# A change to a kernel

A Trainium2 kernel in raw Bass. Each change is traced through the code before it is run; then its result is given, and at the end why.

## The inputs

From the reference program:

~~~python
D_MODEL = 1024
BATCH = 1
SEQ = 1024
DEPTH = 1
DEC_BATCH = 8
DEC_SEQ = 4
PAST_LEN = 1024
PAGE_SIZE = 128
PLE_DIM = 256
GROUP_W = D_MODEL // 4
CONV_W = 3
POOL_WINDOWS = (2, 4, 8, 16)
POOL_GW = GROUP_W // len(POOL_WINDOWS)
POOL_BUF = max(POOL_WINDOWS) - 1
DSA_HEADS = 4
DSA_HD = GROUP_W // DSA_HEADS
IDX_HEADS = 8
IDX_HD = 64
IDX_SCALE = IDX_HEADS ** -0.5 * IDX_HD ** -0.5
TOPK_MAX = 256
DIFF_HEADS = 4
DIFF_VD = GROUP_W // DIFF_HEADS
DIFF_QD = DIFF_VD // 2
D_FF = 2816
Q_BLOCK = 128
EPS = 1e-6
SPLIT_SIZES = (GROUP_W, GROUP_W, GROUP_W,
               GROUP_W,
               DSA_HEADS * DSA_HD, DSA_HD, DSA_HD,
               IDX_HEADS * IDX_HD, IDX_HEADS, IDX_HD,
               DIFF_HEADS * 2 * DIFF_QD, DIFF_HEADS * 2 * DIFF_QD, DIFF_HEADS * DIFF_VD)
D_IN = sum(SPLIT_SIZES)
kernel_name = 'hymba_style_hybrid_decode_step'
~~~

The reference program's inputs, by name, type and shape:

~~~text
x_prompt: float32 [1, 1024, 1024]
x_sample: float32 [8, 4, 1024]
state_conv_a: float32 [1, 8, 2, 256]
state_pool: float32 [1, 8, 15, 256]
state_ffn: float32 [1, 8, 2, 2816]
cache_c_k: float32 [80, 1, 128, 64]
cache_c_v: float32 [80, 1, 128, 64]
cache_c_idx: float32 [80, 1, 128, 64]
cache_d_k: float32 [80, 1, 128, 4, 64]
cache_d_v: float32 [80, 1, 128, 4, 64]
page_table: int32 [8, 8]
p_prompt: float32 [1, 1, 1024, 256]
p_sample: float32 [1, 8, 4, 256]
norm_mix: float32 [1, 1024]
w_in: float32 [1, 1024, 2760]
conv_a: float32 [1, 3, 256]
pool_maps: float32 [1, 4, 64, 64]
pool_scale: float32 [1, 256]
diff_lambda: float32 [1, 4, 32]
diff_subln: float32 [1, 64]
w_out: float32 [1, 1024, 1024]
norm_ffn: float32 [1, 1024]
w_gate: float32 [1, 1024, 2816]
w_up: float32 [1, 1024, 2816]
conv_ffn: float32 [1, 3, 2816]
w_down: float32 [1, 2816, 1024]
norm_ple: float32 [1, 1024]
w_ple_gate: float32 [1, 1024, 1024]
w_ple: float32 [1, 256, 1024]
norm_final: float32 [1024]
~~~

## The kernel

This version passes the check below. Parts that the changes do not touch are left out, as marked.

~~~python
import math
from contextlib import ExitStack
import numpy as np
import concourse.bass as bass
from concourse import mybir
P = 128
D = 1024
KC = D // P
SEQ, DB, DT = 1024, 8, 4
NS = DB * DT
NT = SEQ + NS
QT = SEQ // P
PAST, PAGE = 1024, 128
NPG = PAST // PAGE
# ... lines 15 to 19 left out
HD = 64
# ... lines 21 to 33 left out
PROJ = ([(name, c) for c in range(2) for name in ("gc", "gh", "gb")] + [("ka", 0)] + [("qi", j) for j in range(4)]
        + [("cv", 0), ("dv", 0), ("dv", 1), ("pv", 0), ("pv", 1), ("dk", 0), ("dk", 1), ("dq", 0), ("dq", 1), ("cq", 0), ("cq", 1)])
NZ = len(PROJ)
# ... lines 37 to 40 left out
GB, PV, CQ, DQ = 0, 2, 4, 6
# ... lines 42 to 44 left out
SC_AT = {i: sum((j + 1) * P for j in TILES if j < i) for i in TILES}
SC_S = sum((j + 1) * P for j in TILES)
SC_N = SC_S + NK
# ... lines 48 to 50 left out
W_OUT = NZ
# ... lines 52 to 56 left out
OUTS = {"y": (KC, P, NT), "st_mix": (P, 2, 1 + DB, 17), "st_ffn": (P, FC, 1 + DB, 2), "c_k": (HD, NT), "c_v": (HD, NT),
# ... lines 58 to 64 left out
CONST, CONST_N = layout([("ident", P), ("rep", P), ("newmask", NS), ("dmask", DB * NS), ("lam_a", 1), ("lam_b", 1),
                         ("inv_w", 2), ("inv_cnt", 32), ("headones", P), ("kneg", 1 + NTOP), ("kdiff", 1 + NTOP),
                         ("kmul", 1 + NTOP), ("kadd", 1 + NTOP)])
EARLY, EARLY_N = layout([("hsel", 8), ("sel0", 32), ("sel1", 32), ("e0", P), ("e1", P), ("maps", 2 * P),
                         ("st_conv", 2 * DB * 2), ("st_pool", 2 * DB * 15), ("lam", P)])
PARAM, PARAM_N = layout([("g_mix", KC), ("g_ffn", KC), ("g_ple", KC), ("g_final", KC), ("conv_a", 6),
                         ("pool_scale", 2), ("conv_ffn", FC * 3), ("subln", 1)])
def ff_block(kind, f, half=0):
# ... lines 73 to 76 left out
QUANTA = [("pa", n, 0, 24, n) for n in range(NZ)]
ORDER = list(range(NZ))
for b in range(NZ):
    ORDER.append(b)
    QUANTA += [("pb", b, c, 24, len(ORDER) - 1) for c in range(2)]
for m in range(KC):
    ORDER.append(W_OUT + m)
    QUANTA.append(("out", m, 0, 24, len(ORDER) - 1))
def add_chunk(f):
    for kind in ("g", "u"):
        ORDER.append(ff_block(kind, f))
        QUANTA.append((kind, f, 0, 24, len(ORDER) - 1))
def add_down(g):
    for half in range(2):
        ORDER.append(ff_block("d", 2 * g, half))
        QUANTA.extend(("d", g, 4 * half + m, 6, len(ORDER) - 1) for m in range(4))
# ... lines 93 to 98 left out
Q_OF = {q[:3]: n for n, q in enumerate(QUANTA)}
NQ = len(QUANTA)
NFIRST = len(ORDER)
LAST_Q = {q[4]: n for n, q in enumerate(QUANTA)}
FIRST_Q = {q[4]: n for n, q in reversed(list(enumerate(QUANTA)))}
PROMPT = ("diff", "dsa")
ITEMS = [("none", 0, 0)] * 2
for kind in PROMPT:
    ITEMS += [(kind, i, h) for i in range(TA) for h in range(4)]
A_END = len(ITEMS)
IDX_STEP = A_END + 6
ITEMS += [("none", 0, 0)] * 13
B_FIRST = len(ITEMS)
samples_left = list(range(DB))
for i in TILES:
    for h in range(4):
        ITEMS.append(("diff", i, h))
        if samples_left and (h == 3 or (h == 1 and i > TILES[0])):
            ITEMS.append(("sdiff", samples_left.pop(0), 0))
DSA_B = len(ITEMS)
pairs_left = list(range(DB // 2))
for i in TILES:
    for h in range(4):
        ITEMS.append(("dsa", i, h))
        if h == 1 and i > TILES[0]:
            ITEMS.append(("sdsa", pairs_left.pop(0), 0))
B_END = len(ITEMS)
ITEMS += [("none", 0, 0)] * 4
NN = len(ITEMS)
NPOS = 4 * NN
UNITS = [(i, a, min(512, (i + 1) * P - a), p) for i in [TA - 1] + TILES for a in range(0, (i + 1) * P, 512) for p in range(4)]
NU_A = 4
NU = len(UNITS)
UNITS_AT = {}
for u in range(NU):
    if u < NU_A:
        place = 4 * (u // 2) + u % 2
    else:
        v = u - NU_A
        place = 4 * (IDX_STEP + v // 6) + (0, 0, 1, 1, 2, 3)[v % 6]
    UNITS_AT.setdefault(place, []).append(u)
TILE_UNITS = {i: 1 + max(u for u in range(NU) if UNITS[u][0] == i) for i in [TA - 1] + TILES}
SIDX_STEP = B_FIRST - 1
assert 4 * (IDX_STEP + 6) == 4 * SIDX_STEP
def spread(total, places):
    weight = sum(w for _, w in places)
    out, done = {}, 0
    for place, w in places:
        done += w
        out[place] = round(total * done / weight)
    return out
MM = [(n, j) for n, q in enumerate(QUANTA) for j in range(q[3]) if q[0] != "pa"]
N_PB, N_OUT = 2 * NZ * 24, KC * 24
PROJ_END = 31
FFN_STEP = B_FIRST + 1
ISSUED = {}
# ... lines 155 to 161 stand in the diff
def issue(p):
    return range(ISSUED[p - 1] if p else 0, ISSUED[p])
START, DONE = {}, {}
for p in range(NPOS):
    for a in issue(p):
        n, j = MM[a]
        START.setdefault(n, p)
        DONE[n] = p
for n in range(NZ):
    START[n] = DONE[n] = -1
def limit(n):
    return min([NPOS - 1] + [START[a] for a in (n,) if a in START])
FREE_AT, HI_AT, LO_AT, CONV_AT, TANH_AT, MUL_AT, AH_AT, AL_AT = ({} for _ in range(8))
def put(table, place, what):
    table.setdefault(max(place, 0), []).append(what)
    return max(place, 0)
for n in range(NZ, NQ):
    kind, f, c = QUANTA[n][:3]
    last = limit(n + 2)
    if kind in ("pb", "out", "d"):
# ... lines 182 to 184 left out
        last = min(last, limit(down))
# ... lines 186 to 191 left out
for s in range(NZ + 2, NFIRST):
    first = limit(FIRST_Q[s])
    at = put(HI_AT, min(DONE[LAST_Q[s - 3]] + 2, first), s)
    put(LO_AT, min(at + 1, first), s)
def pos_after(name, c):
    n = Q_OF["pb", PROJ.index((name, c)), 1]
# ... lines 198 to 202 left out
def stage_places(stages, first, last):
    slots = [(n, p) for n in range(first, last) for p in (1, 2)]
    assert len(stages) <= len(slots)
    return {slots[k * len(slots) // len(stages)]: s for k, s in enumerate(stages)}
A_STAGE_AT = stage_places(A_STAGES, 3, ITEMS.index(("dsa", TA - 1, 0)))
B_STAGE_AT = stage_places(B_STAGES, SIDX_STEP + 1, DSA_B)
# ... lines 209 to 212 left out
for t in range(TA, QT + 1):
    MISC_AT.setdefault(V_STEP + t - TA, []).append(("v", t))
MAPS_STEP = {c: n + 1 for n, c in POOLB_STEP.items()}
for c in range(2):
    MISC_AT.setdefault(MAPS_STEP[c], []).extend(("maps", c, 1 + half) for half in range(2))
WCOL_STEP = V_STEP + QT - TA + 1
MISC_AT.setdefault(WCOL_STEP, []).append(("wcol",))
QIS_STEP = 1 + pos_after("qi", 3) // 4
MIX_STEP = A_END + 4
# ... lines 222 to 227 stand in the diff
def ends_tile(n):
    return 0 <= n < NN and ITEMS[n][0] in PROMPT and ITEMS[n][2] == 3
USES = []
for n in range(NN):
    if n >= 2 and ITEMS[n - 2][0] in ("sdiff", "sdsa"):
        USES.append(("so", n - 2))
    if ends_tile(n - 4):
        USES.append(("y", n - 4))
    USES += MISC_AT.get(n, [])
    if n >= 1:
        USES += [("tr", n - 1, c) for c in range(chunks(n - 1))]
USE_OF = {use: k for k, use in enumerate(USES)}
TR_OF = {use: sum(a[0] != "so" for a in USES[:k]) for k, use in enumerate(USES)}
def build(nc, d):
# ... lines 242 to 244 left out
    with ExitStack() as ctx:
        def sb(name, shape, dt=f32):
            return ctx.enter_context(nc.sbuf_tensor(name, shape, dt))
        def sem(name):
            return ctx.enter_context(nc.semaphore(name))
        AT_H = 0
        AT_XA = AT_H + KC * NT
        AT_XB = AT_XA + 2 * KC * NA
        AT_Z = AT_XB + 2 * KC * NB
# ... lines 254 to 259 left out
        def at(name, shape, word, dt=f32):
            n = 1
            for a in shape[1:]:
                n *= a
            assert word + n <= MEM
            return nc.alloc_sbuf_tensor_at(name, shape, dt, offset=base + 4 * word)
        H = at("H", [P, KC, NT], AT_H)
# ... lines 267 to 280 left out
        SC = at("SC", [P, SC_N], AT_XB)
        PT_b = at("PT_b", [P, 2, SEQ], AT_XB + SC_N)
        ah_a, al_a = at("ah_a", [P, 3, NA], AT_XB + SC_N + 2 * SEQ, f32r), at("al_a", [P, 3, NA], AT_XB + SC_N + 2 * SEQ + 3 * NA, f32r)
        kring = at("kring", [P, 4, NPG, PAGE], AT_XB + SC_N)
# ... lines 285 to 287 left out
        od, osqs, omean, orstd = (at(name, [P, 64], JUNK + NK + 64 * a) for a, name in enumerate(("od", "osqs", "omean", "orstd")))
        Pb_b = at("Pb_b", [P, 3, NT], AT_Z + GC * NT)
        relu_b, srelu = at("relu_b", [P, 2, 2, 512], AT_Z + GC * NT), at("srelu", [P, 2, NT], AT_Z + GC * NT + 2048)
        pages = at("pages", [P, 2 * NPG * 256], AT_Z + KI2 * NT)
        qcz, qdz = at("qcz", [P, DB // 2, 32], AT_Z + KI2 * NT + 4096), at("qdz", [P, 2, DB, 32], AT_Z + KI2 * NT + 4224)
        so = at("so", [P, DB, 64], AT_Z + KI2 * NT + 4736)
# ... lines 294 to 296 left out
        EXT = 2 + NBP + DB * 6
# ... lines 298 to 300 left out
        st_out = at("st_out", [P, FC, 1 + DB, 2], AT_TN + 3 * NB)
# ... lines 302 to 309 left out
        ptab = sb("ptab", [1, DB * NPG], i32)
        ST = sb("ST", [P, 2, 1 + DB, 17])
        st_in = sb("st_in", [P, FC, DB, 2])
# ... lines 313 to 319 left out
        qis, wsel = sb("qis", [P, DB // 2, IDXH * DT]), sb("wsel", [P, 2, NS])
# ... lines 321 to 339 left out
        def flat(u, rows=slice(0, P)):
            return ps8[rows, 2 * (u % 2):2 * (u % 2) + 2].rearrange("p a b -> p (a b)")
        samples = lambda a: a[:, SEQ:NT].rearrange("p (b t) -> p b t", t=DT)
        part_a, part_b = slice(0, NA), slice(NA, NT)
# ... lines 344 to 363 left out
        s_const, s_early, pt_in = sem("constants_loaded"), sem("early_constants"), sem("page_table_loaded")
# ... lines 365 to 369 left out
        dense_mm = sem("dense_products")
# ... lines 371 to 382 left out
        def load_block(sp, block, slot):
            src = d["weights"][block] if type(block) is int else d["weights"][bass.ds(block, 1)].rearrange("o p k m -> p (o k) m")
            sp.dma_start(wr[:, slot], src).then_inc(w_raw[slot], 16)
        def three(t, w_at, x_at, k):
            return ((wh, wl, wh)[t])[:, w_at, k], (x_at[0], x_at[0], x_at[1])[t]
        class Norm:
            def __init__(self, signals, turn, src, gain, rows, sums, factors, split=None):
                self.turn, self.signals = turn, signals
                self.src, self.gain, self.rows, self.sums, self.factors = src, p_(gain), rows, sums, factors
                self.split = split
                self.width = factors.shape[-1]
                self.full, self.rest = self.width // P, self.width % P
                self.sq, self.sum, self.stat, self.std, self.diag, self.bcast, self.xn, self.hi, self.lo, self.rec = signals
            def until(self, eng, signal, value):
                each = {self.sq: KC, self.sum: KC - 1, self.xn: KC, self.hi: KC, self.lo: KC}.get(signal, 1)
# ... lines 398 to 400 left out
            def square(self, act, k):
                if k >= 3:
                    self.until(act, self.sum, k - 2)
                nc.scalar.activation(self.rows[0 if k == 0 else 1 + k % 2], self.src(k), ACT.Square).then_inc(self.sq, 1)
# ... lines 405 to 442 left out
            def dve_scale(self, dve, k):
# ... lines 444 to 447 left out
                nc.vector.scalar_tensor_tensor(self.rows[1 + k % 2], self.src(k), self.gain[:, k:k + 1], self.factors,
# ... lines 449 to 458 left out
            def dve_split(self, dve, first, last):
                for k in range(first, last):
# ... lines 461 to 476 left out
        norm_final = Norm(second_norms, 2, lambda k: H[:, k], "g_final", tn(TN), bank(0), two(4, 3)[:, 0:NT])
        conv_done, pool_done = sem("convolved"), sem("pooled")
        idx_mm, idx_relu, idx_acc = sem("idx_product"), sem("idx_relu"), sem("idx_sum")
        lam_sum, lam_exp = sem("lambda_sums"), sem("lambda_exps")
        qk_mm, row_max, neg_max = sem("logits_product"), sem("logits_masked"), sem("negated_maxima")
# ... lines 482 to 488 stand in the diff
        sidx_mm, sidx_relu, sscore_mm, sscored = sem("sidx_product"), sem("sidx_relu"), sem("sscore_product"), sem("sample_scored")
        dsq, drstd, dy = sem("dhead_squares"), sem("dhead_rstd"), sem("dhead_out")
        sc_saved, ssc_saved = (sem("scores_saved"), 16 * len(TILES)), (sem("sample_scores_saved"), 16)
        sc_back, ssc_back = (sem("scores_back"), 16 * len(TILES)), (sem("sample_scores_back"), 16)
        y_hi_a, y_lo_a, x_again_a, h_out_a = sem("mixer_hi_a"), sem("mixer_lo_a"), sem("x_again_a"), sem("residual_mixed_a")
        ag_cp, ag_conv, ag_tanh, a_mul = sem("gate_copied_a"), sem("gate_convolved_a"), sem("gate_tanh_a"), sem("gate_times_up_a")
        a_hi, a_lo, h_ffn_a = sem("mlp_hi_a"), sem("mlp_lo_a"), sem("residual_mlp_a")
        def real(n):
            return sum(item[0] != "none" for item in ITEMS[:max(n, 0)])
        def maps_of(n):
            return {"none": 0, "dsa": 1}.get(ITEMS[n][0], 2)
        def unit(n, m=0):
            return sum(maps_of(a) for a in range(n)) + m
        def tile_no(n):
            return sum(item[0] in PROMPT for item in ITEMS[:n]) // 4
        def diff_tiles(n):
            return sum(item[0] == "diff" for item in ITEMS[:n]) // 4
# ... lines 506 to 515 left out
        SCALE = {"diff": DIFF_SCALE, "sdiff": DIFF_SCALE, "dsa": DSA_SCALE, "sdsa": DSA_SCALE}
        LAST_A_UNIT = unit(A_END)
        def freed(n):
            kind, f, c = QUANTA[n][:3]
            return {"pa": (evac, f + 1), "pb": (evac, NZ + 2 * f + c + 1), "out": (h_out_a, f + 1), "g": (ag_cp, f + 1),
                    "u": (a_mul, f + 1), "d": (h_ffn_a, KC * f + c + 1)}[kind]
        def pe_quantum(pe, n, j):
# ... lines 523 to 537 left out
            if kind == "d":
                cols = slice(0, NA)
                w, x = three(t, s % 3, (ah_a[:, (2 * f + k) % 3], al_a[:, (2 * f + k) % 3]), 4 * k + c % 4)
            elif kind == "pb":
                cols = slice(0, CB)
                w, x = three(t, s % 3, (xh_b[:, k, c * CB:(c + 1) * CB], xl_b[:, k, c * CB:(c + 1) * CB]), k)
            else:
                cols = slice(0, NA)
                w, x = three(t, s % 3, (xh_a[:, k], xl_a[:, k]), k)
            last = nc.tensor.matmul(out[:, cols], w, x, start=j == 0, stop=j == count - 1)
            if j == count - 1:
                last.then_inc(dense_mm, 1)
        def pe_first_projection(pe):
            for n in range(NZ):
# ... lines 552 to 566 left out
        def act_evacuate(act, n):
            kind, f, c, count, s = QUANTA[n]
            act.wait_ge(dense_mm, n + 1)
            name, j = PROJ[f]
            cols, w = (part_a, NA) if kind == "pa" else (slice(NA + c * CB, NA + (c + 1) * CB), CB)
            src = bank(6 + n % 2)[:, 0:w]
            if name in ("cv", "dv"):
                act.wait_ge(conv_done, 2 if kind == "pa" else 4)
            if name == "ka":
                for half in range(2):
                    r = slice(HD * half, HD * half + HD)
                    nc.scalar.activation(Z[r, KC2, cols], src[0:HD], ACT.Copy)
                    last = nc.scalar.activation(Z[r, KI2, cols], src[HD:P], ACT.Copy)
            else:
                (where, slot), j = z_of(name, j)
                last = nc.scalar.activation(where[:, slot + j, cols], src, ACT.Copy)
            last.then_inc(evac, 1)
        def act_first_projection(act):
            for n in range(NZ + 1):
                if n:
                    act_evacuate(act, n - 1)
                if 3 <= n + 2 < NZ + 2:
# ... lines 589 to 597 left out
        def act_dense(act, place):
            for n in FREE_AT.get(place, ()):
# ... lines 600 to 602 left out
                if kind == "g":
                    act.wait_ge(dense_mm, n + 1)
# ... lines 605 to 607 left out
            for f in TANH_AT.get(place, ()):
                act.wait_ge(ag_conv, f + 1)
                nc.scalar.activation(ge_a[:, f % 2, 0:NA], gv_a[:, f % 2, 0:NA], ACT.Tanh).then_inc(ag_tanh, 1)
            for f in AH_AT.get(place, ()):
                act.wait_ge(a_mul, f + 1)
                if f >= 3:
                    act.wait_ge(dense_mm, Q_OF["d", (f - 3) // 2, KC - 1] + 1)
                nc.scalar.activation(ah_a[:, f % 3], gv_a[:, f % 2, 0:NA], ACT.Copy).then_inc(a_hi, 1)
            for s in HI_AT.get(place, ()):
                hi_of(act, s)
        def dve_first_projection(dve, link):
            for n in range(NZ + 1):
                if 3 <= n + 2 < NZ + 2:
# ... lines 621 to 633 left out
        def dve_dense(dve, link, place):
            for n in FREE_AT.get(place, ()):
                kind, f, c = QUANTA[n][:3]
                if kind == "out":
                    dve.wait_ge(dense_mm, n + 1)
                    nc.vector.tensor_tensor(H[:, f, part_a], H[:, f, part_a], bank(6 + n % 2)[:, 0:NA], ALU.add).then_inc(h_out_a, 1)
                if kind == "d":
                    dve.wait_ge(dense_mm, n + 1)
# ... lines 642 to 644 left out
            for f in CONV_AT.get(place, ()):
                dve_gate_conv(dve, link, f)
            for f in MUL_AT.get(place, ()):
# ... lines 648 to 650 left out
                dve.wait_ge(dense_mm, n + 1)
                nc.vector.tensor_tensor(v, v, bank(6 + n % 2)[:, 0:NA], ALU.mult).then_inc(a_mul, 1)
            for f in AL_AT.get(place, ()):
                dve.wait_ge(a_hi, f + 1)
                nc.vector.tensor_tensor(al_a[:, f % 3], gv_a[:, f % 2, 0:NA], ah_a[:, f % 3].bitcast(f32), ALU.subtract).then_inc(a_lo, 1)
            for s in LO_AT.get(place, ()):
# ... lines 657 to 669 left out
        def dve_conv(dve, link, c, second):
            cols, w = (part_b, NBP) if second else (part_a, NA)
            first = cols.start
            dve.wait_ge(evac, NZ + 2 * PROJ.index(("gb", c)) + 2 if second else PROJ.index(("gb", c)) + 1)
# ... lines 674 to 697 left out
            nc.vector.tensor_tensor(H[:, GB + c, first:first + w], H[:, GB + c, first:first + w], T[:, 0:w], ALU.mult).then_inc(conv_done, 1)
# ... lines 699 to 701 left out
        def dve_pool(dve, link, c, second):
            cols, w = (part_b, NBP) if second else (part_a, NA)
            first = cols.start
            dve.wait_ge(evac, NZ + 2 * PROJ.index(("pv", c)) + 2 if second else PROJ.index(("pv", c)) + 1)
# ... lines 706 to 725 left out
            def finish(half, sums, win):
# ... lines 727 to 729 left out
                if not second:
                    table = c_("inv_cnt")[r, 16 * c:16 * c + 16]
# ... lines 732 to 755 left out
        def pe_misc(pe, use):
            pe_use(pe, use)
            kind = use[0]
            if kind == "v":
                t = use[1]
                w, cols = (P, slice(t * P, t * P + P)) if t < QT else (NS, slice(SEQ, NT))
                pe.wait_ge(evac, NZ if t < TA else NZ + 2 * PROJ.index(("dv", 1)) + 2)
# ... lines 763 to 796 left out
        def idx_cols(u):
            i, a, w, p = UNITS[u]
            src = relu_a if u < NU_A else relu_b
            dst = SC_a[:, a:a + w] if u < NU_A else SC[:, SC_AT[i] + a:SC_AT[i] + a + w]
            return src[:, u % 2, :, 0:w], dst
        def pe_idx_unit(pe, u):
            i, a, w, p = UNITS[u]
            if u == 0:
                pe.wait_ge(evac, NZ)
            if u == NU_A:
                pe.wait_ge(evac, 3 * NZ)
# ... lines 808 to 823 left out
        def dve_idx_unit(dve, link, u):
            i, a, w, p = UNITS[u]
            r, dst = idx_cols(u)
# ... lines 827 to 849 left out
        def act_idx_samples(act):
            act.wait_ge(evac, NZ + 2 * PROJ.index(("qi", 3)) + 2)
# ... lines 852 to 862 left out
        def pe_sidx(pe):
            pe.wait_ge(k_in, 16 * NPG * DB)
# ... lines 865 to 893 left out
        class Top:
# ... lines 895 to 912 left out
            def count(self, j, src, scalar, op):
                at, S, rows = self.arrays[j]
                scalar = scalar if type(scalar) is float else self.col(scalar, j, rows)
                return nc.vector.tensor_scalar(self.junk[0:rows, 0:S], src, scalar, 0.0, op, ALU.add, accum_out=self.col(CNT, j, rows))
# ... lines 917 to 957 left out
            def act_step(self, act, k, out):
                act.wait_ge(self.cand_set, k + 1)
                for t, j in enumerate(self.by_act):
# ... lines 961 to 966 left out
            def ties(self, dve, link, js, first, final):
                if first:
# ... lines 969 to 1001 left out
        def dve_stage(dve, link, n, p):
            s = A_STAGE_AT.get((n, p))
# ... lines 1004 to 1006 left out
            elif s == "ties":
                top_a.ties(dve, link, [0], True, True)
            elif s == "mask":
                top_a.thresholds(dve, link)
                top_a.mask(dve, link, 0)
            elif s is not None:
                top_a.step(dve, link, s)
            s = B_STAGE_AT.get((n, p))
# ... lines 1015 to 1020 left out
            elif type(s) is tuple and s[0] == "ties":
                top_b.ties(dve, link, range(3 * s[1], 3 * s[1] + 3), s[1] == 0, s[1] == 1)
            elif type(s) is tuple:
# ... lines 1024 to 1026 left out
            elif s is not None:
                top_b.step(dve, link, s)
        def act_stage(act, n, p):
            s = B_STAGE_AT.get((n, p))
# ... lines 1031 to 1047 left out
        def diff_pages(half):
            return pages[:, half * 2048:half * 2048 + 2048].rearrange("p (g c) -> p g c", c=512)
        def dsa_keys(j):
            return pages[:, 2048 * (j % 2):2048 * (j % 2) + 1024]
        def dsa_values(j, b):
            a = 2048 * (j % 2) + 1024 + 512 * b
            return pages[:, a:a + 512].rearrange("p (g c) -> p g c", c=HD)
        def pe_logits(pe, n):
            kind, i, h = ITEMS[n]
            u = unit(n)
# ... lines 1058 to 1063 left out
            if n == B_FIRST:
                pe.wait_ge(sscored, 1)
            if kind in PROMPT:
                S = (i + 1) * P
                for a in range(0, S, 512):
                    w = min(512, S - a)
                    for m in range(2):
                        if kind == "diff":
                            r = HD * (h % 2) + 32 * m
                            part, q, k = slice(r, r + 32), DQ + h // 2, DK + h // 2
                        else:
                            part, q, k = slice(HD * m, HD * m + HD), CQ + h // 2, KC2
                        last = nc.tensor.matmul(flat(u + m)[:, a:a + w], H[part, q, i * P:(i + 1) * P], Z[part, k, a:a + w],
                                                start=True, stop=True)
                        if a + w == S:
# ... lines 1079 to 1085 stand in the diff
                            keys = Z[:, DK + c, SEQ:NT] if m else diff_pages(half)[:, :, c * P:(c + 1) * P]
                            w = NS if m else 512
                            last = nc.tensor.matmul(flat(u + m)[0:32, half * 512:half * 512 + w], qdz[:, c, i], keys, start=c == 0, stop=c == 1)
                    last.then_inc(qk_mm, 1)
            else:
                pe.wait_ge(c_in[i % 2], 16 * 4 * NPG * (i // 2 + 1))
                for m in range(2):
                    for half in range(1 if m else 2):
                        w = NS if m else 512
                        at = PAST * m + 512 * half
                        dst = flat(u + m)[0:32, half * 512:half * 512 + w]
                        keys = Z[:, KC2, SEQ:NT] if m else dsa_keys(i)[:, 512 * half:512 * half + 512]
                        nc.tensor.matmul(dst, qcz[:, i], keys, start=True, stop=False)
                        last = nc.tensor.matmul(dst, c_("rep", NS)[:, 32 * i:32 * i + 32], SC[0:NS, SC_S + at:SC_S + at + w],
                                                start=False, stop=True)
                    last.then_inc(qk_mm, 1)
        def pe_outputs(pe, n):
            kind, i, h = ITEMS[n]
# ... lines 1104 to 1107 left out
            if kind in PROMPT:
                tile = tile_no(n)
                if h == 0 and tile:
                    pe.wait_ge(o_read, tile)
                for b in range(i + 1):
                    v = dtok[:, b, HD * h:HD * h + HD] if kind == "diff" else ctok[:, b, 0:HD]
                    at = 256 * (tile % 2) + HD * h
# ... lines 1115 to 1120 stand in the diff
                        if kind == "sdiff":
                            v = diff_pages(g // 4)[:, g % 4, 256 + c * P:256 + (c + 1) * P] if g < NPG else dtok[0:NS, QT, c * P:(c + 1) * P]
                            out, p = bank(4)[:, c * 32:c * 32 + 32], pt[0:rows, g * 32:g * 32 + 32]
                        else:
                            v = dsa_values(i, c)[:, g] if g < NPG else ctok[0:NS, QT, 0:HD]
                            out, p = bank(4)[0:HD, c * 16:c * 16 + 16], pt[0:rows, g * 32 + c * 16:g * 32 + c * 16 + 16]
                        last = nc.tensor.matmul(out, v, p, start=g == 0, stop=g == NPG)
            last.then_inc(pv_mm, 1)
        def pe_transposes(pe, n, c):
            kind, i, h = ITEMS[n]
            if c >= chunks(n):
                return
            if c == 0:
                pe.wait_ge(combined, real(n) + 1)
# ... lines 1135 to 1138 left out
            else:
                for g in range(NPG + 1):
                    w = P if g < NPG else NS
# ... lines 1142 to 1150 left out
        def pe_mixers(pe, place):
            n, p = divmod(place, 4)
            for u in UNITS_AT.get(place, ()):
                pe_idx_unit(pe, u)
            if n == SIDX_STEP and p == 0:
                pe_sidx(pe)
            if n == SIDX_STEP and p == 2:
                pe_sscore(pe)
            if place == 4 * SIDX_STEP + 3:
                norm_ffn_a.pe_sums(pe)
            if place == 4 * SIDX_STEP + 6:
# ... lines 1162 to 1168 left out
            if p == 2:
                for use in MISC_AT.get(n, ()):
# ... lines 1171 to 1175 left out
        def act_exp(act, n):
            kind, i, h = ITEMS[n]
            if kind == "none":
                return
            act.wait_ge(neg_max, real(n) + 1)
# ... lines 1181 to 1187 left out
        def act_sample(act, n):
            kind, i, h = ITEMS[n]
            if kind not in ("sdiff", "sdsa"):
                return
            act.wait_ge(pv_mm, real(n) + 1)
            if kind == "sdiff":
                last = nc.scalar.activation(so[:, i], bank(4)[:, 0:64], ACT.Copy)
            else:
                o = bank(4)[0:HD, 0:32].rearrange("p (b h t) -> p h b t", b=2, h=4)
                for h in range(4):
                    half = slice(HD * (h % 2), HD * (h % 2) + HD)
                    last = nc.scalar.activation(samples(H[half, CQ + h // 2])[:, 2 * i:2 * i + 2], o[:, h], ACT.Copy)
            last.then_inc(use_cp, 1)
        def act_tile(act, n):
            if not ends_tile(n):
                return
            kind, i, h = ITEMS[n]
            act.wait_ge(tr_mm, TR_OF["y", n] + 1)
            for j in range(2):
                dst = H[:, (DQ if kind == "diff" else CQ) + j, i * P:(i + 1) * P]
                last = nc.scalar.activation(dst, bank(4)[:, j * P:(j + 1) * P], ACT.Copy, scale=subln[:, :] if kind == "diff" else 1.0)
            last.then_inc(use_cp, 1)
        def act_transposed(act, n, c):
            kind, i, h = ITEMS[n]
# ... lines 1212 to 1214 left out
            if c == 0 and real(n - 1):
                act.wait_ge(pv_mm, real(n - 1))
# ... lines 1217 to 1220 left out
            else:
                nc.scalar.activation(pt[:, 0:NPG * 32], bank(4)[:, 0:NPG * 32], ACT.Copy)
                last = nc.scalar.activation(pt[0:NS, NPG * 32:NPG * 32 + 32], bank(4)[0:NS, NPG * 32:NPG * 32 + 32], ACT.Copy)
            last.then_inc(use_cp, 1)
        def act_sample_copies(act):
            act.wait_ge(zeroed, 1)
            for h in range(4):
                half = slice(HD * (h % 2), HD * (h % 2) + HD)
                for par in range(2):
                    last = nc.scalar.activation(qcz[HD * par:HD * par + HD, :, par * 16 + h * 4:par * 16 + h * 4 + 4],
                                                samples(H[half, CQ + h // 2])[:, par:DB:2], ACT.Copy)
            last.then_inc(copied, 1)
            for c in range(2):
                for r in range(4):
                    part = slice(32 * r, 32 * r + 32)
# ... lines 1236 to 1252 left out
        def act_mixers(act, place):
            n, p = divmod(place, 4)
            for u in UNITS_AT.get(place, ()):
                act_idx_unit(act, u)
            if n == SIDX_STEP and p == 1:
# ... lines 1258 to 1268 left out
            if p == 2:
                for use in MISC_AT.get(n, ()):
# ... lines 1271 to 1278 left out
                if n == B_FIRST:
# ... lines 1280 to 1286 left out
            if place == 4 * B_FIRST:
                norm_ffn_a.act_stat(act)
            if place in (4 * B_FIRST + 3, 4 * B_FIRST + 4):
                for k in range(4):
                    norm_ffn_a.act_hi(act, k + 4 * (place - 4 * B_FIRST - 3))
        def dve_maxima(dve, link, n):
            kind, i, h = ITEMS[n]
# ... lines 1294 to 1298 left out
            if real(n):
                dve.wait_ge(combined, real(n))
            for m in range(maps_of(n)):
                u = unit(n, m)
                dve.wait_ge(qk_mm, u + 1)
                src, top = flat(u), mx[:, c + m:c + m + 1]
                if kind in PROMPT:
                    S = (i + 1) * P
                    mask = causal(i) if kind == "diff" or i < TA - 1 else sample_mask(i)
                    last = nc.vector.tensor_tensor_reduce(out=logits(n, m)[:, 0:S], in0=src[:, 0:S], in1=mask, scale=1.0,
                                                          scalar=-3e38, op0=ALU.add, op1=ALU.max, accum_out=top)
                elif m == 1 and kind == "sdiff":
                    last = nc.vector.tensor_tensor_reduce(out=logits(n)[0:32, PAST:NK], in0=src[0:32, 0:NS],
                                                          in1=c_("dmask", NS)[:, i * NS:(i + 1) * NS], scale=1.0,
                                                          scalar=-3e38, op0=ALU.add, op1=ALU.max, accum_out=top[0:32])
                else:
                    at, w = (PAST, NS) if m else (0, PAST)
                    last = nc.vector.tensor_scalar(logits(n)[0:32, at:at + w], src[0:32, 0:w], 0.0, -3e38, ALU.add, ALU.max,
                                                   accum_out=top[0:32])
                last.then_inc(row_max, 1)
            dve.wait_ge(row_max, unit(n) + maps_of(n))
# ... lines 1320 to 1325 left out
        def dve_finish(dve, link, n):
            kind, i, h = ITEMS[n]
# ... lines 1328 to 1330 left out
            dve.wait_ge(exp_done, real(n) + 1)
# ... lines 1332 to 1337 left out
            elif kind == "dsa":
                nc.vector.reciprocal(rs4[:, a:a + 1], sm[:, c:c + 1]).then_inc(combined, 1)
            else:
                k = cf[0:32, c:c + 1]
                link(nc.vector.reciprocal(k, sm[0:32, c:c + 1]))
                if kind == "sdiff":
                    link(nc.vector.tensor_tensor(k, k, small[0:32, 33:34], ALU.mult))
                nc.vector.tensor_scalar(logits(n)[0:32, 0:NK], logits(n)[0:32, 0:NK], k, None, ALU.mult).then_inc(combined, 1)
        def dve_tile(dve, link, n):
            if not ends_tile(n):
                return
            kind, i, h = ITEMS[n]
            tile = tile_no(n)
            dve.wait_ge(pv_mm, real(n) + 1)
            dve.wait_ge(combined, real(n) + 1)
# ... lines 1353 to 1372 left out
        def dve_sdiff_sum(dve, chain):
            last = max(n for n, item in enumerate(ITEMS) if item[0] == "sdiff")
# ... lines 1375 to 1377 left out
            for h in range(4):
                c, half = h // 2, slice(HD * (h % 2), HD * (h % 2) + HD)
# ... lines 1380 to 1392 left out
        def dve_mixers(dve, chain, place):
            link = chain.link
            n, p = divmod(place, 4)
            for u in UNITS_AT.get(place, ()):
                dve_idx_unit(dve, link, u)
            if n == SIDX_STEP and p == 3:
# ... lines 1399 to 1413 left out
            if p == 2:
# ... lines 1415 to 1417 left out
                if n == B_FIRST:
# ... lines 1419 to 1426 left out
                dve_finish(dve, link, n)
            for m in range(1, KC):
                if place == sq_place(m) + 1:
                    norm_ffn_a.add(dve, m)
            if place == 4 * B_FIRST + 1:
                norm_ffn_a.dve_diag(dve)
# ... lines 1433 to 1484 stand in the diff
        BLOCK_OFF = W_OUT - OB
        y_hi_b, y_lo_b = sem("mixer_hi_b"), sem("mixer_lo_b")
        x_again_b = [sem(f"x_again_b{k}") for k in range(2)]
        h_out = sem("residual_mixed_b")
        st_loaded, st_stored, mix_stored = sem("ffn_state_loaded"), sem("ffn_state_stored"), sem("mixer_state_stored")
# ... lines 1490 to 1496 left out
        def product_b(pe, first_bank, slot, ready=None):
            order = [(k, c) for k in range(KC) for c in range(2)] if ready else [(k, c) for c in range(2) for k in range(KC)]
            for k, c in order:
                if ready and c == 0:
                    ready(k)
                cols = slice(c * CB, (c + 1) * CB)
# ... lines 1503 to 1506 left out
        def act_mix_b(act):
            act.wait_ge(dy, 2)
            act.wait_ge(use_cp, len(USES))
            act.wait_ge(dense_mm, NQ)
# ... lines 1511 to 1558 left out
        def chunk(a, f):
            return a[:, bass.ds(f, 1)].rearrange("p o x y -> p (o x) y")
        def pe_gate_up(pe, g, s):
            for q in range(2):
                f, n, slot = 2 * g + q, gate_block(g, q, s), gate_slot(q, s)
                first = s == 0 and q == 0
                pe.wait_ge(w_lo, n + 1)
                if not first:
                    pe.wait_ge(g_cp, f)
                product_b(pe, 0, slot, (lambda k: norm_ffn_b.until(pe, norm_ffn_b.lo, k + 1)) if first else None).then_inc(w_used, 1)
                pe.wait_ge(w_lo, n + 2)
                if not first:
# ... lines 1571 to 1573 left out
        def pe_down(pe, g, s):
            pe.wait_ge(b_lo, 2 * g + 2)
            for m in range(KC):
# ... lines 1577 to 1579 left out
                for c in range(2):
# ... lines 1581 to 1583 left out
                    for q in range(2):
                        cols = slice(c * CB, (c + 1) * CB)
# ... lines 1586 to 1616 left out
        def dve_gate_up(dve, chain, g, s):
            link = chain.link
            for q in range(2):
# ... lines 1620 to 1623 left out
                nc.vector.tensor_copy(e[:, 0:2], gtail[:, bass.ds(f, 1)].rearrange("p o t -> p (o t)"))
                nc.vector.tensor_copy(es[:, :, 0:2], chunk(st_in, f))
                nc.vector.tensor_copy(w, p_("conv_ffn")[:, bass.ds(3 * f, 3)]).then_inc(w_conv, 1)
# ... lines 1627 to 1682 left out
        def sp_last_part(sp):
            for n in range(OB, OB + 3):
                sp.wait_ge(dense_mm, LAST_Q[n - 3] + 1)
                load_block(sp, n + BLOCK_OFF, n % 3)
            for n in range(OB + 3, FB + 4):
                sp.wait_ge(w_used, n - 3 - OB + 1)
                load_block(sp, n + BLOCK_OFF, n % 3)
            def load_group(s, g):
# ... lines 1691 to 1694 left out
                for j, (what, value) in enumerate(before):
                    sp.wait_ge(what, value)
                    load_block(sp, n + j + BLOCK_OFF, (FB + 4 + j) % 3)
# ... lines 1698 to 1700 left out
            for n, what, value in ((PL - 2, w_used, KC + 4 * GROUPS), (PL - 1, d_mm, (GROUPS - 2) * V + KC), (PL, d_mm, (GROUPS - 1) * V),
                                   (PL + 1, d_mm, (GROUPS - 1) * V + KC), (PG, d_mm, GROUPS * V), (PG + 1, ple_mm, 12), (PG + 2, ple_mm, 24)):
                sp.wait_ge(what, value)
                load_block(sp, n + BLOCK_OFF, n % 3)
            for m in range(3, KC):
                sp.wait_ge(w_used, KC + 4 * GROUPS + m - 2)
                load_block(sp, PG + m + BLOCK_OFF, (PG + m) % 3)
# ... lines 1708 to 1722 left out
        def pe_ple(pe):
            pe.wait_ge(p_lo, 2)
            pe.wait_ge(h_ffn, ALL_FF)
            for m in range(KC):
                n = PL + m // 4
                pe.wait_ge(w_lo, n + 1)
                for c in range(3):
# ... lines 1730 to 1732 left out
                    for q in range(2):
                        cols = slice(c * TC, (c + 1) * TC)
# ... lines 1735 to 1745 left out
        def pe_gate(pe):
            for m in range(KC):
# ... lines 1748 to 1752 left out
                for k, c in order:
                    if m == 0 and c == 0:
                        norm_ple.until(pe, norm_ple.lo, k + 1)
                    cols = slice(c * TC, (c + 1) * TC)
# ... lines 1757 to 1791 left out
        block = ctx.enter_context(nc.Block())
        @block.sync
        def _(sp):
            for k in range(KC):
                sp.dma_start(H[:, k, part_a], d["xT"][k, :, part_a]).then_inc(x_loaded[k // 2], 16)
            for n in range(3):
# ... lines 1798 to 1806 stand in the diff
            for a in range(2):
                sp.wait_ge(y_rows[a], 16 * KC // 2)
        @block.gpsimd
        def _(pool):
            pool.dma_start(cst[:, :], d["consts"]).then_inc(s_const, 16)
            pool.dma_start(par[:, :], d["params"]).then_inc(s_const, 16)
            pool.dma_start(ptab[:, :], d["page_table"]).then_inc(pt_in, 16)
# ... lines 1814 to 1824 left out
            def store(dst, src, name, j):
                pool.wait_ge(evac, NZ + 2 * PROJ.index((name, j)) + 2)
                pool.dma_start(dst, src).then_inc(outs_stored, 16)
# ... lines 1828 to 1840 left out
            for j, (at, S, rows) in enumerate(arrays_b):
# ... lines 1842 to 1867 left out
        def _(act):
# ... lines 1869 to 1878 left out
            for place in range(NPOS):
# ... lines 1880 to 1901 left out
        def _(dve):
# ... lines 1903 to 1918 left out
            for place in range(NPOS):
# ... lines 1920 to 1941 left out
        def _(pe):
# ... lines 1943 to 1946 left out
            for place in range(NPOS):
# ... lines 1948 to 1959 left out
def weight_blocks(w_in, w_out, w_gate, w_up, w_down, w_ple, w_ple_gate):
# ... lines 1961 to 1963 left out
    for name, j in PROJ:
        w = np.concatenate([w_in[:, a:a + n] for a, n in COLS_OF[name](j)], axis=1)
        out.append(rows(np.pad(w, ((0, 0), (0, P - w.shape[1])))))
# ... lines 1967 to 1981 left out
def constants():
# ... lines 1983 to 1990 left out
    own = (np.arange(DB)[None, :, None] == tok // DT) & (tok % DT <= tok[:, None, None] % DT)
# ... lines 1992 to 2047 left out
def kernel(**inputs):
# ... lines 2049 to 2056 left out
    c_pages = _np.concatenate([_np.concatenate([ck, ci], axis=2).transpose(0, 2, 1), cv], axis=2)
# ... lines 2058 to 2060 left out
    d_pages = _np.concatenate([dkT, dv.reshape(n_phys, PAGE, 256)], axis=2)
# ... lines 2062 to 2073 left out
    for name, shape in OUTS.items():
# ... lines 2075 to 2098 left out
~~~

## The check

Each version is built for the chip and then run in the instruction-level simulator with its race detector on. The run must end, and the outputs must be finite and agree with the reference within bounds. A version can fail by a data race, a semaphore race, a deadlock, NaN or inf, wrong values, a read of memory that it has not written, or a refusal by the build. The simulator fills memory that was never written with NaN and refuses most reads of bytes that still belong to an earlier tile.

## Change 1, to the kernel above

~~~diff
--- before.py
+++ after.py
@@ -155,7 +155,7 @@
 ISSUED |= spread(N_PB, [(p, 1) for p in range(0, 4 * PROJ_END)])
 ISSUED |= {p: n + N_PB for p, n in spread(N_OUT, [(p, 1) for p in range(4 * PROJ_END, 4 * (SIDX_STEP - 1) + 4)]).items()}
 ISSUED |= {p: n + N_PB + N_OUT for p, n in spread(len(MM) - N_PB - N_OUT, [
-    (p, 5.0 if p < 4 * DSA_B else 9.0) for p in range(4 * FFN_STEP, NPOS)]).items()}
+    (p, 1.0 if p < 4 * DSA_B else 1.2) for p in range(4 * FFN_STEP, NPOS)]).items()}
 for p in range(NPOS):
     if p not in ISSUED:
         ISSUED[p] = ISSUED[p - 1]
@@ -222,6 +222,20 @@
 SDIFF_TAIL = max(n for n, item in enumerate(ITEMS) if item[0] == "sdiff") + 3
 MISC_AT.setdefault(SDIFF_TAIL + 1, []).append(("dsum",))
 assert max(MAPS_STEP.values()) < MIX_STEP - 1 and WCOL_STEP < MIX_STEP - 1, (MAPS_STEP, WCOL_STEP, MIX_STEP)
+SDIFF = [n for n, item in enumerate(ITEMS) if item[0] == "sdiff"]
+SDSA = [n for n, item in enumerate(ITEMS) if item[0] == "sdsa"]
+def page_places(table, pages, first, last):
+    for k, page in enumerate(pages):
+        table.setdefault(first + k * (last - first) // len(pages), []).append(page)
+IDX_PAGES_AT, KEYS_AT, VALUES_AT, DSA_PAGES_AT = {}, {}, {}, {}
+page_places(IDX_PAGES_AT, [(b, g) for b in range(DB) for g in range(NPG)], 4 * PROJ_END, 4 * SIDX_STEP - 4)
+for b in range(DB):
+    own = [(b, g) for g in range(NPG)]
+    page_places(KEYS_AT, own, 4 * SDIFF[b - 1] + 1 if b else 4 * B_FIRST - 2, 4 * SDIFF[b] - 2)
+    page_places(VALUES_AT, own, 4 * SDIFF[b - 1] + 10 if b else 4 * B_FIRST - 2, 4 * SDIFF[b] + 6)
+for j in range(DB // 2):
+    page_places(DSA_PAGES_AT, [(j, b, g) for b in range(2) for g in range(NPG)],
+                4 * (SDSA[j - 2] if j >= 2 else SDIFF[DB - 1]) + 10, 4 * SDSA[j] - 3)
 def chunks(n):
     kind, i, h = ITEMS[n]
     return 0 if kind == "none" else (i + 4) // 4 if kind in PROMPT else 1
@@ -482,7 +496,7 @@
         exp_done, combined = sem("exponentials"), sem("maps_combined")
         tr_mm, use_cp, pv_mm = sem("transposed"), sem("transposes_copied"), sem("values_product")
         ss_ready, head_rstd, yt_ready, o_read = sem("head_squares"), sem("head_rstd"), sem("tile_output"), sem("tile_read")
-        k_in, d_in = sem("idx_pages"), sem("diff_pages")
+        k_in, dk_in, dv_in = sem("idx_pages"), sem("diff_keys"), sem("diff_values")
         c_in = [sem("dsa_pages0"), sem("dsa_pages1")]
         zeroed, copied, wsel_set = sem("sample_zeroed"), sem("sample_copied"), sem("wsel_set")
         qis_copied = sem("idx_samples_copied")
@@ -1079,7 +1093,7 @@
                             last.then_inc(qk_mm, 1)
             elif kind == "sdiff":
                 pe.wait_ge(copied, 2)
-                pe.wait_ge(d_in, 16 * NPG * (i + 1))
+                pe.wait_ge(dk_in, 16 * NPG * (i + 1))
                 for m in range(2):
                     for half in range(1 if m else 2):
                         for c in range(2):
@@ -1115,6 +1129,8 @@
                     last = nc.tensor.matmul(bank(5)[:, at:at + HD], pt[:, b * P:(b + 1) * P], v, start=b == 0, stop=b == i)
             else:
                 pe_use(pe, ("so", n))
+                if kind == "sdiff":
+                    pe.wait_ge(dv_in, 16 * NPG * (i + 1))
                 for c in range(2):
                     for g in range(NPG + 1):
                         rows = P if g < NPG else NS
@@ -1433,52 +1449,55 @@
             if place in (4 * B_FIRST + 3, 4 * B_FIRST + 4):
                 k = 4 * (place - 4 * B_FIRST - 3)
                 norm_ffn_a.dve_split(dve, k, k + 4)
-        def load_page(sp, dst, src_of, no, done):
-            page = sp.value_load(ptab[0:1, bass.ds(no, 1)], min_val=0, max_val=d["c_pages"].shape[0] - 1)
-            sp.dma_start(dst, src_of(bass.ds(page, 1))).then_inc(done, 16)
-        def sp_idx_pages(sp):
-            sp.wait_ge(dense_mm, 3 * NZ)
-            for b in range(DB):
-                r = slice(HD * (b % 2), HD * (b % 2) + HD)
-                for g in range(NPG):
-                    load_page(sp, kring[r, b // 2, g], lambda i: d["c_pages"][i, HD:P, 0:P].rearrange("o p c -> p (o c)"), b * NPG + g, k_in)
-        def sp_diff_pages(sp, b):
-            if b == 0:
+        def page_no(sp, no):
+            return sp.value_load(ptab[0:1, bass.ds(no, 1)], min_val=0, max_val=d["c_pages"].shape[0] - 1)
+        def one(src):
+            return src.rearrange("o p c -> p (o c)")
+        def sp_idx_page(sp, b, g):
+            if (b, g) == (0, 0):
+                sp.wait_ge(dense_mm, 3 * NZ)
+            r = slice(HD * (b % 2), HD * (b % 2) + HD)
+            page = page_no(sp, b * NPG + g)
+            sp.dma_start(kring[r, b // 2, g], one(d["c_pages"][bass.ds(page, 1), HD:P, 0:P])).then_inc(k_in, 16)
+        def sp_diff_keys(sp, b, g):
+            if (b, g) == (0, 0):
                 sp.wait_ge(sidx_mm, 1)
                 sp.wait_ge(idx_mm, NU)
-            else:
-                sp.wait_ge(pv_mm, real(ITEMS.index(("sdiff", b - 1, 0))) + 1)
-            for g in range(NPG):
-                load_page(sp, pages[:, g * 512:g * 512 + 512], lambda i: d["d_pages"][i].rearrange("o p c -> p (o c)"), b * NPG + g, d_in)
-        def sp_dsa_pages(sp, j):
-            sp.wait_ge(pv_mm, real(ITEMS.index(("sdiff", DB - 1, 0) if j < 2 else ("sdsa", j - 2, 0))) + 1)
-            for b in range(2):
-                r = slice(HD * b, HD * b + HD)
-                for g in range(NPG):
-                    load_page(sp, dsa_keys(j)[r, g * P:(g + 1) * P], lambda i: d["c_pages"][i, 0:HD, 0:P].rearrange("o p c -> p (o c)"),
-                              (2 * j + b) * NPG + g, c_in[j % 2])
-                    load_page(sp, dsa_values(j, b)[:, g], lambda i: d["c_pages"][i, :, P:P + HD].rearrange("o p c -> p (o c)"),
-                              (2 * j + b) * NPG + g, c_in[j % 2])
-        DIFF_PAGES_AT = {4 * B_FIRST + 1: 0} | {4 * (ITEMS.index(("sdiff", b - 1, 0)) + 2) + 2: b for b in range(1, DB)}
-        DSA_PAGES_AT = {4 * (ITEMS.index(("sdiff", DB - 1, 0)) + 2) + 2 + j: j for j in range(2)}
-        DSA_PAGES_AT |= {4 * (ITEMS.index(("sdsa", j - 2, 0)) + 2) + 2: j for j in range(2, DB // 2)}
+            elif g == 0:
+                sp.wait_ge(qk_mm, unit(SDIFF[b - 1]) + 1)
+            page = page_no(sp, b * NPG + g)
+            sp.dma_start(pages[:, g * 512:g * 512 + 256], one(d["d_pages"][bass.ds(page, 1), :, 0:256])).then_inc(dk_in, 16)
+        def sp_diff_values(sp, b, g):
+            if g == 0 and b:
+                sp.wait_ge(pv_mm, real(SDIFF[b - 1]) + 1)
+            page = page_no(sp, b * NPG + g)
+            sp.dma_start(pages[:, g * 512 + 256:g * 512 + 512], one(d["d_pages"][bass.ds(page, 1), :, 256:512])).then_inc(dv_in, 16)
+        def sp_dsa_page(sp, j, b, g):
+            if (b, g) == (0, 0):
+                sp.wait_ge(pv_mm, real(SDIFF[DB - 1] if j < 2 else SDSA[j - 2]) + 1)
+            r = slice(HD * b, HD * b + HD)
+            page = page_no(sp, (2 * j + b) * NPG + g)
+            sp.dma_start(dsa_keys(j)[r, g * P:(g + 1) * P], one(d["c_pages"][bass.ds(page, 1), 0:HD, 0:P])).then_inc(c_in[j % 2], 16)
+            sp.dma_start(dsa_values(j, b)[:, g], one(d["c_pages"][bass.ds(page, 1), :, P:P + HD])).then_inc(c_in[j % 2], 16)
         def sp_second_part(sp):
             at = {}
-            for s in range(NZ, NFIRST):
+            for s in range(NZ + 3, NFIRST):
                 at.setdefault(max(DONE[LAST_Q[s - 3]], 0), []).append(s)
             for place in range(NPOS):
                 if place == 0:
                     sp.wait_ge(dense_mm, NZ)
                     sp.dma_start(early[:, :], d["early"]).then_inc(s_early, 16)
+                for b, g in IDX_PAGES_AT.get(place, ()):
+                    sp_idx_page(sp, b, g)
+                for b, g in KEYS_AT.get(place, ()):
+                    sp_diff_keys(sp, b, g)
+                for b, g in VALUES_AT.get(place, ()):
+                    sp_diff_values(sp, b, g)
+                for j, b, g in DSA_PAGES_AT.get(place, ()):
+                    sp_dsa_page(sp, j, b, g)
                 for s in at.get(place, ()):
                     sp.wait_ge(dense_mm, LAST_Q[s - 3] + 1)
                     load_block(sp, ORDER[s], s % 3)
-                if place == 4 * IDX_STEP:
-                    sp_idx_pages(sp)
-                if place in DIFF_PAGES_AT:
-                    sp_diff_pages(sp, DIFF_PAGES_AT[place])
-                if place in DSA_PAGES_AT:
-                    sp_dsa_pages(sp, DSA_PAGES_AT[place])
         OB, FB = NFIRST, NFIRST + KC
         PL, PG = FB + 3 * FC, FB + 3 * FC + 2
         NLOADS = PG + KC
@@ -1798,9 +1817,9 @@
                 load_block(sp, n, n)
             for k in range(KC):
                 sp.dma_start(H[:, k, part_b], d["xT"][k, :, part_b]).then_inc(xb_loaded[k // 2], 16)
-            for n in range(3, NZ):
+            for n in range(3, NZ + 3):
                 sp.wait_ge(dense_mm, n - 2)
-                load_block(sp, n, n % 3)
+                load_block(sp, ORDER[n], n % 3)
             sp_second_part(sp)
             sp_last_part(sp)
             sp_store(sp)
~~~

### Trace

1. The hunks in order.
- `ISSUED`: the mlp weights per place go from 5.0/9.0 to 1.0/1.2.
- New `SDIFF`, `SDSA`, `page_places` and four place tables.
- `d_in` becomes `dk_in` and `dv_in`.
- `pe_logits` waits `dk_in`; `pe_outputs` adds a `dv_in` wait for sdiff.
- Page loaders: one page per call, spread over places, writing `kring` and `pages`.
- `sp_second_part`: weight loads start at NZ+3, and pages come before weights in a place.
- Sync block: the loop that starts at 3 runs to NZ+3 with `ORDER[n]`.

2. Constants. `pairs_left.pop(0)` runs once per tile after the first and has four entries, so TILES has five tiles and TA is 3 with QT 8. A_END = 2+24 = 26, IDX_STEP = 32, B_FIRST = 39, SIDX_STEP = 38, which agrees with the assert (4*38). The sdiff items fall at 43, 46, 49, 52, 55, 58, 61, 64; DSA_B = 67; the sdsa items at 73, 78, 83, 88; NN = 95, NPOS = 380.

3. Rate. There are 108 places (160..267) and 112 places (268..379). Old weights sum to 540+1008 = 1548, new to 108+134.4 = 242.4. The new average rates are 1/242.4 and 1.2/242.4 of the total, against old 5/1548 and 9/1548: 0.00413 and 0.00495, old 0.00323 and 0.00581. Both new rates lie between the two old ones. Does any weight block start too soon? With about 24 matmuls a block and peak speed below the old peak, the distance from `DONE[s-3]` to the start of s is no shorter than the old minimum. The last cumulative value rounds to the whole total, so every matmul is issued. The first mlp place issues slightly more matmuls than before; their operand waits are in unprinted lines 523 to 537, and they are semaphore waits.

4. Prefix loop. For n = NZ, NZ+1, NZ+2 the wait is `dense_mm >= n-2`. Quantum n-3 is a "pa" quantum with index n-3, so the old `LAST_Q[s-3] + 1` is also n-2. `ORDER[NZ+k]` is k, and slot n%3 equals s%3. Products 0..n-3 being complete implies the raw block n-3 was split and read. The old code merely had an extra wait on NZ before them. `early` still follows `wait_ge(dense_mm, NZ)`. No block is loaded twice or skipped: the next loop begins at NZ+3.

5. `kring`. Pages go from place 124 with k*24//64, the last at 124+23 = 147. The first call waits `dense_mm >= 3*NZ`, the end of every pb product, hence of the `xh_b`/`xl_b` reads below it. The old call at 128 came behind the load after out block 0 (done at place 127), a slightly stronger wait. Does that matter? `PT_b`, `ah_a` and `kring` share these words; the first two are used in the B phase and FFN, and `xh_b` is done. Lines 285 to 287 are unprinted. `pe_sidx` still waits 16*8*8 = 1024 increments, matched by 64 loads. The page table is first read after this same dense wait, as its `value_load` follows it.

6. Diff keys. The first is at 154, waiting `sidx_mm` 1 and `idx_mm` NU; PE runs `pe_sidx` at place 152, and its pages were all issued by 147. `values(0,0)` has no wait of its own. Could it overwrite index data early? It is also at 154, but the KEYS loop runs first in a place, so the same sequencer has already passed both waits.

7. Keys for b >= 1 wait `qk_mm >= unit(SDIFF[b-1]) + 1`. That is the first map only. Is the second map still reading pages? For m = 1 the code takes `keys = Z[:, DK + c, SEQ:NT]`, so no. The m = 0 increment sits on its last matmul, and matmuls complete in program order, as the Trainium skill states for TensorE. Keys write columns 0:256 of each page; V reads start at 256, so values of b-1 stay whole.

8. Values for b >= 1 wait `pv_mm >= real(SDIFF[b-1])+1`, one increment per real item, after all value reads. They write 256:512, which keys never touch. Consumer: `dv_in >= 128*(b+1)`, 8 loads of 16 each, before the first value matmul.

9. Can different increments meet one wait? Keys of b+1 start after qk of b, itself behind `dk_in` 128*(b+1). Values of b+1 start after pv of b, behind `dv_in` of the same count. Each semaphore is full before a later batch adds to it.

10. Deadlock through the SP order. Keys for item 46 go at 173+k*9//8, last 180; the old whole batch went at 182. So logits find keys issued earlier than before. Values for 46 go at 182..189, that is up to 4n+5, later than the old 182. Can PE stall at `dv_in` while SP waits for PE? Outputs follow the transposes of item n, and `USES` puts ("tr", n) in step n+1 after MISC, which PE runs at p == 2, so not before 4n+6. A weight load at place at most 4n+5 only waits for dense work PE reaches before that.

11. At place 185 SP waits qk of item 46 with values(1) partly issued. Logits of 46 need keys(1), issued by 180; the earlier pv of 43 needs values(0), last at 154+21 = 175. No cycle. Last trip: b = 7, keys from 4*61+1 = 245 to before 254, values from 254 to before 262, item 64.

12. DSA. j = 0 runs 266..287, consumer near 292; j = 1 266..306, consumer near 312; j = 2 302..327, j = 3 322..347. Each batch's first wait is on pv of sdiff 7 (implies all dk and dv loads landed) or of sdsa j-2, which frees its half. Count per j: 2*8*2 = 32 = 4*NPG. j = 2 adds to `c_in[0]` only after sdsa 0 passed 512.

13. Operand checks. `d["d_pages"][ds, :, 0:256]` gives [128, 256] against a 256-column target; `c_pages` slices are unchanged in shape. Value loads: 64+128+64 = 256, as before (64+64+128). One more semaphore; printed names do not show the total near the 256 on the core, of which some are reserved. No printed line still uses `d_in` or `load_page`.

14. Weighing: no step found an unordered access or a cycle. The riskiest new access is the early key load over a page buffer whose values are still live, closed by `qk_mm` plus the column split and `keys = Z[...]` for m = 1. Second is the late values load, closed by the transposes sitting at p == 2 or later. The unprinted dense placing lines leave some doubt. The forecast is that the version passes.

Verdict before the run: it passes the check (chance of passing: 86 in 100).

### Result

The version failed with a data race.

~~~text
RaceCondition: Single-core race (core 0)
READ(ptab) without proper synchronization with prior op WRITE(ptab) that updates page_table_loaded to 16, but this READ only waited on page_table_loaded >= 0. The prior op is SDMA packets on SWDGE queue 0 (qPoolDynamic) engines 0,1,2,3,4,5,6,7,8,9,10,11,12,13,14,15 (#2 on engine 0).
Prior Instruction I-4700 :  PL DMACopy out=[dt.int32@ptab_set:[[64, 1], [4, 16], [1, 4]]] in=[dt.int32@in_page_table_set:[[4, 16], [1, 1], [1, 4]]] queue=qPoolDynamic mode=Copy oob_is_err=True cce_op=AluOpType.bypass single_packet=False ant_dge_precooked=False  update:S[page_table_loaded]+=16
Current Instruction I-222 :  SP TensorLoad wait:S[dense_products]>=66 out=[R[SP_tmp_load_ptab_221]] in=[dt.int32@ptab_set:[[64, 1], [1, 1]]] 
~~~

## Trying a fix

The SP `value_load` of `ptab` waited only for `dense_products` 66. Its sole printed writer, Pool's `ptab` DMA, raises `page_table_loaded` to 16; the read counted 0 of it. NZ is 22, so 66 is `3 * NZ`: the wait of `sp_idx_page` for (0, 0). `page_places` puts that call at place 124. The old first read, at 128, came after the load at 127 that waited `dense_mm` 67, out block 0. That product's operands likely carried order after the table's arrival; 66 does not. Starting the range at `4 * PROJ_END` exposed the gap. A repair must order SP after the DMA's full count. One wait before the first lookup does so at the fault and serves every later key, value and dsa lookup on the same sequencer.

~~~diff
--- before.py
+++ after.py
@@ -1456,4 +1456,5 @@
         def sp_idx_page(sp, b, g):
             if (b, g) == (0, 0):
+                sp.wait_ge(pt_in, 16)
                 sp.wait_ge(dense_mm, 3 * NZ)
             r = slice(HD * (b % 2), HD * (b % 2) + HD)
~~~

The wait for 16 orders the first `ptab` read, and all later ones on SP, after the table DMA. Pool issues that DMA near its start, before the left-out waits, so no cycle appears; no count or space changes. The remaining risk is a second fault behind the first: the `kring` writes also moved ahead of the wait for 67, and left-out users of those words or stores may have leaned on it. That is the main doubt, and a pass is likelier. Chance of passing: 82 in 100.

The patched version passed the check.

The run confirms that the patch removes the reported race and that nothing hidden behind it failed the check; the feared `kring` fault did not show, and the patched version was not run on a chip. The patch cures the fault: the wait covers the load's full count. All the spread page loads stay. The account of how the old 67 carried the order guesses at left-out lines, which the run leaves open.

## Why change 1 failed

The deciding rule, which the Trainium skill also gives, is that a DMA's full semaphore increment shows that its data has landed; a count of dense products does not by itself. Before the change no printed SP line waited on `pt_in` either. The protection was indirect: the lookups stood behind the wait for the first out product, which likely carried the order through lines left out.

On a chip the order is missing too, and a stale page number would fetch a wrong page. With 66 dense products in between, such a late table is improbable; whether a chip would show it is not run.

The trace in hindsight. Step 5 stopped short at this point: "The page table is first read after this same dense wait, as its `value_load` follows it." That is true of the order on SP, but the step let a TensorE count stand as evidence that a Pool-issued DMA had landed, without asking which wait ties `dense_mm` to `pt_in`. The printed code names `pt_in` only in its declaration and in the Pool DMA's `.then_inc(pt_in, 16)`.

The same step noticed that the old call had "a slightly stronger wait", and weighed that loss for `kring`, not for `ptab`.

Step 14 then stated that "no step found an unordered access" and ranked the key and value loads riskiest. Step 13 counted the value loads correctly but checked their number and shapes, not what orders the table they read. The place arithmetic in steps 2, 5, 10 and 12 recounts correctly. The patched version keeps all of those places.

To carry over. When a change moves reads earlier on a queue, list every operand they read, the index table included, and find the wait, direct or through other engines, that covers its load; a weaker wait on another semaphore may have lost an indirect ordering.
